# A change to a kernel

A Trainium2 kernel in Tile for eight cores. Each change is traced through the code before it is run; then its result is given, and at the end why.

## The inputs

From the reference program:

~~~python
D_MODEL = 1024
BATCH = 1
SEQ = 1024
DEPTH = 1
HEAD_DIM = 64
MIX_WIDTH = D_MODEL
A_WIDTH = MIX_WIDTH // 2
B_WIDTH = MIX_WIDTH - A_WIDTH
A_HEADS = A_WIDTH // HEAD_DIM
B_HEADS = B_WIDTH // (2 * HEAD_DIM)
DIL_PATTERNS = ((128, 1), (512, 4), (2048, 16))
BAND_BLOCK = 128
Q_BLOCK = 128
N_EXPERTS = 32
TOP_K = 4
D_FF = D_MODEL
SWIGLU_LIMIT = 7.0
SWIGLU_ALPHA = 1.702
MOE_BLOCK = 128
RMS_EPS = 1e-6
ATTN_SCALE = HEAD_DIM ** -0.5
IN_SIZES = (A_WIDTH, A_WIDTH, A_WIDTH, B_WIDTH, B_WIDTH, B_WIDTH)
IN_WIDTH = sum(IN_SIZES)
IN_SPLITS = tuple(int(v) for v in np.cumsum(IN_SIZES)[:-1])
kernel_name = 'hymba_style_dilated_diffattn_moe_block'
_drawn_inputs = setup_float32
def setup_float32(seed: int = 0) -> dict:
    key = jax.random.key(0)
    ks = jax.random.split(key, 24)
    def nrm(k, shape, scale):
        return jax.random.normal(k, shape, jnp.float32) * scale
    def gain(k, shape):
        return 1.0 + nrm(k, shape, 0.05)
    L = DEPTH
    return {
        'x': nrm(ks[0], (BATCH, SEQ, D_MODEL), 1.0),
        'c': nrm(ks[1], (BATCH, D_MODEL), 1.0),
        'w_ada': nrm(ks[2], (L, D_MODEL, 6 * D_MODEL), 0.5 * D_MODEL ** -0.5),
        'b_ada': nrm(ks[3], (L, 6 * D_MODEL), 0.02),
        'norm1_g': gain(ks[4], (L, D_MODEL)),
        'w_in': nrm(ks[5], (L, D_MODEL, IN_WIDTH), D_MODEL ** -0.5),
        'a_q_norm_g': gain(ks[6], (L, HEAD_DIM)),
        'a_k_norm_g': gain(ks[7], (L, HEAD_DIM)),
        'b_q_norm_g': gain(ks[8], (L, HEAD_DIM)),
        'b_k_norm_g': gain(ks[9], (L, HEAD_DIM)),
        'lambda_q1': nrm(ks[10], (L, HEAD_DIM), 0.1),
        'lambda_k1': nrm(ks[11], (L, HEAD_DIM), 0.1),
        'lambda_q2': nrm(ks[12], (L, HEAD_DIM), 0.1),
        'lambda_k2': nrm(ks[13], (L, HEAD_DIM), 0.1),
        'diff_norm_g': gain(ks[14], (L, 2 * HEAD_DIM)),
        'w_out': nrm(ks[15], (L, MIX_WIDTH, D_MODEL), MIX_WIDTH ** -0.5),
        'norm2_g': gain(ks[16], (L, D_MODEL)),
        'w_router': nrm(ks[17], (L, D_MODEL, N_EXPERTS), D_MODEL ** -0.5),
        'b_router': nrm(ks[18], (L, N_EXPERTS), 0.01),
        'w_gate_up': nrm(ks[19], (L, N_EXPERTS, D_MODEL, 2 * D_FF), D_MODEL ** -0.5),
        'b_gate_up': nrm(ks[20], (L, N_EXPERTS, 2 * D_FF), 0.01),
        'w_down': nrm(ks[21], (L, N_EXPERTS, D_FF, D_MODEL), D_FF ** -0.5),
        'b_down': nrm(ks[22], (L, N_EXPERTS, D_MODEL), 0.01),
    }
def setup_float32(seed=0):
    import zlib
    import numpy as np
    out = dict(_drawn_inputs(seed))
    spreads = {}
    factors = {'norm1_g': 3.248,
     'a_q_norm_g': 8.0,
     'a_k_norm_g': 8.0,
     'b_q_norm_g': 5.846,
     'b_k_norm_g': 5.38,
     'lambda_q1': 200.0,
     'lambda_q2': 72.592,
     'diff_norm_g': 4.256,
     'b_router': 15.411,
     'b_gate_up': 40.199,
     'b_down': 48.97,
     'norm2_g': 3.112,
     'lambda_k2': 8.0}
    for name, (base, spread) in spreads.items():
        noise = np.random.default_rng([zlib.crc32(name.encode()), seed]).standard_normal(out[name].shape)
        drawn = base * np.exp(spread * noise) if base else spread * noise
        out[name] = jnp.asarray(drawn.astype(out[name].dtype))
    for name, factor in factors.items():
        out[name] = (out[name] * factor).astype(out[name].dtype)
    return out
def setup_inputs():
    return {k: jnp.asarray(v).astype(jnp.bfloat16) for k, v in setup_float32(0).items()}
~~~

## The kernel

This version passes the check below. Parts that the changes do not touch are left out, as marked.

~~~python
import numpy as np
from concourse import mybir
import concourse.bass as bass
from concourse.kernels.custom_comms import mesh
G8 = [list(range(8))]
BF = mybir.dt.bfloat16
F16 = mybir.dt.float16
F32 = mybir.dt.float32
I32 = mybir.dt.int32
AF = mybir.ActivationFunctionType
OP = mybir.AluOpType
AX = mybir.AxisListType
# ... lines 13 to 23 left out
def host_tables():
# ... lines 25 to 35 left out
    for par in range(2):
        tb.append(caus(par * 128 + i[:, None] - (u[None, :] - 768)))
        tb2.append(np.stack([caus((par - k) * 128 + i[None, :] - i[:, None]) for k in range(2)], 1).reshape(128, 256))
    t["tabB"] = np.stack(tb).astype(np.float16)
    t["tab2B"] = np.stack(tb2).astype(np.float16)
    sl = []
    for r in range(8):
        sa = 2.0 ** -(r + 1)
        sb = 2.0 ** -(2 * (r // 2 + 1))
        sl.append(np.stack([sa * u, sb * u, sb * u])[None])
    t["slrow"] = np.stack(sl).astype(np.float16)
    t["identh"] = np.eye(128).astype(np.float16)
    tri = (i[:, None] < i[None, :]).astype(np.float16)
    t["tri"] = tri
    return t
def kernel(tc, ins, outs):
    nc = tc.nc
    out = outs[0]
    pid = nc.partition_id()
    par = pid % 2
    T = {k: nc.inline_tensor(v, name="ct_" + k) for k, v in host_tables().items()}
    import contextlib
    es = contextlib.ExitStack()
    with es:
        dp = es.enter_context(tc.tile_pool(name="dram", bufs=1, space=bass.MemoryType.DRAM))
        cp = es.enter_context(tc.sbuf_pool(name="const", bufs=1))
        wp = es.enter_context(tc.sbuf_pool(name="wts", bufs=1))
        pools = {}
        phase = contextlib.ExitStack()
        es.enter_context(phase)
        def set_psum(**kw):
            phase.close()
            for k, n in kw.items():
                pools[k] = phase.enter_context(tc.tile_pool(name="ps" + k, bufs=n, space=bass.MemoryType.PSUM, reuse_waits="tile"))
        def pA(shape, dt=F32):
            return pools["A"].tile(shape, dt, name="pa", tag="pa")
        def pB(shape, dt=F32):
# ... lines 73 to 81 stand in the diff
        part = dp.tile([1152, 1024], BF, name="part")
        gd = dp.tile([16, 128], F16, name="gd")
        identh = cp.tile([128, 128], F16, name="identh")
        identb = cp.tile([128, 128], BF, name="identb")
        tri = cp.tile([128, 128], F16, name="tri")
        eps = cp.tile([128, 1], F32, name="eps")
        ones16 = cp.tile([128, 128], F16, name="ones16")
        vrow = cp.tile([128, 128], BF, name="vrow")
        vcol = cp.tile([128, 32], F32, name="vcol")
        vc2 = cp.tile([128, 80], F32, name="vc2")
        gateB = cp.tile([128, 2, 1024], F16, name="gateB")
        x2 = cp.tile([128, 1024], F32, name="x2")
        modc = cp.tile([128, 48], F32, name="modc")
        G2 = cp.tile([128, 8], F32, name="G2")
# ... lines 96 to 108 stand in the diff
        nc.gpsimd.dma_start(out=vrow2[16:80, :], in_=ins["b_gate_up"][0].rearrange("e (a b) -> (e a) b", b=128))
        ap = es.enter_context(contextlib.ExitStack())
        at = ap.enter_context(tc.sbuf_pool(name="att", bufs=1))
        at2 = ap.enter_context(tc.sbuf_pool(name="att2", bufs=2))
        e0 = ap.enter_context(tc.sbuf_pool(name="xw", bufs=1))
        e1s = ap.enter_context(contextlib.ExitStack())
        e1 = e1s.enter_context(tc.sbuf_pool(name="early", bufs=1))
        wada = e1.tile([128, 8, 768], BF, name="wada", tag="r2")
        wsrc = ins["w_ada"][0].rearrange("(k p) n -> p k n", p=128)
        for h in range(2):
# ... lines 119 to 126 stand in the diff
        nc.sync.dma_start(out=wraw[:, :, 0:64], in_=wi[:, :, bass.ds(pid * 64, 64)])
        nc.sync.dma_start(out=wraw[:, :, 64:128], in_=wi[:, :, bass.ds(pid * 64 + 512, 64)])
        nc.sync.dma_start(out=wraw[:, :, 256:320], in_=wi[:, :, bass.ds(pid * 64 + 1024, 64)])
# ... lines 130 to 136 stand in the diff
        tabB = e1.tile([128, 1024], F16, name="tabB")
        tab2B = at.tile([128, 256], F16, name="tab2B")
        nc.sync.dma_start(out=tabA[:], in_=T["tabA"][:, :])
        nc.sync.dma_start(out=tab2A[:], in_=T["tab2A"][:, :])
        nc.sync.dma_start(out=tabB[:], in_=T["tabB"][bass.ds(par, 1), :, :].rearrange("o p n -> p (o n)"))
        nc.sync.dma_start(out=tab2B[:], in_=T["tab2B"][bass.ds(par, 1), :, :].rearrange("o p n -> p (o n)"))
        nc.sync.dma_start(out=tri[:], in_=T["tri"][:, :])
        gu_t, dn_t = {}, {}
        def load_gu(e, pool, tag):
            gu = pool.tile([128, 8, 2048], BF, name="gu", tag=tag)
            gs = ins["w_gate_up"][0, e].rearrange("(k p) n -> p k n", p=128)
            for h in range(4):
                nc.sync.dma_start(out=gu[:, 2 * h:2 * h + 2, :], in_=gs[:, 2 * h:2 * h + 2, :])
            gu_t[e] = gu
        def load_dn(e, pool, tag):
            dn = pool.tile([128, 8, 1024], BF, name="dn", tag=tag)
            ds_ = ins["w_down"][0, e].rearrange("(k p) n -> p k n", p=128)
# ... lines 154 to 161 stand in the diff
        brr = cp.tile([1, 32], BF, name="brr")
        nc.sync.dma_start(out=brr[:], in_=ins["b_router"][0:1, :])
        nc.sync.dma_start(out=bdn[:], in_=ins["b_down"][0])
# ... lines 165 to 178 stand in the diff
        V.reciprocal(sc[:], sc[:])
        V.tensor_tensor(out=sc[:], in0=sc[:], in1=vcol[:, 0:8], op=OP.mult)
        c2 = at.tile([128, 8, 2], F16, name="c2")
        V.tensor_copy(c2[:, :, 0], sc[:])
        V.tensor_tensor(out=c2[:, :, 1], in0=sc[:], in1=c2[:, :, 0], op=OP.subtract)
        pm = pB([128, 6, 2])
        for j in range(6):
            for k in range(8):
                mm(pm[:, j, :], lhsT=wada[:, k, j * 128:(j + 1) * 128], rhs=c2[:, k, :], start=(k == 0), stop=(k == 7))
        mloc = at.tile([128, 6], F32, name="mloc")
        V.tensor_reduce(out=mloc[:], in_=pm[:], axis=AX.X, op=OP.add)
        V.tensor_tensor(out=mloc[:], in0=mloc[:], in1=vcol[:, 24:30], op=OP.add)
        mesh.tile_mesh_allgather_device(tc, modc[:].rearrange("p (r f) -> p r f", r=8), mloc[:], "R p f -> S p R f", replica_groups=G8)
        mhalf = cp.tile([128, 8], F32, name="mhalf")
        V.memset(mhalf[:], -0.5)
        ssx = at.tile([128, 8], F32, name="ssx")
# ... lines 195 to 274 stand in the diff
            S.mul(vA[:, t, 0:64], pp[:, 256:320], rstd[:, t:t + 1])
            S.mul(vB[:, t, 0:128], pp[:, 320:448], rstd[:, t:t + 1])
            sq = at2.tile([128, 256], F32, name="sq", tag="sq")
            S.activation(sq[:], tq[:], AF.Square)
            yield
            s4 = at2.tile([128, 4], F32, name="s4", tag="s4")
            V.tensor_reduce(out=s4[:], in_=sq[:].rearrange("p (a b) -> p a b", b=64), axis=AX.X, op=OP.add)
# ... lines 282 to 290 stand in the diff
                nc.tensor.transpose(pt[:, j, :], qn[:, j * 64:(j + 1) * 64], identh[:])
            V.tensor_scalar_mul(qTa[0:64, tk], pt[:, 0, :], gq[0:64, 0:1])
# ... lines 293 to 303 stand in the diff
            S.activation(sq[:], tq[:], AF.Square)
            yield
            s4 = at2.tile([128, 2], F32, name="s4q", tag="s4q")
            V.tensor_reduce(out=s4[:], in_=sq[:].rearrange("p (a b) -> p a b", b=64), axis=AX.X, op=OP.add)
# ... lines 308 to 316 stand in the diff
                nc.tensor.transpose(pt[:, j, :], qn[:, j * 64:(j + 1) * 64], identh[:])
# ... lines 318 to 324 stand in the diff
                tab2 = lambda b: tab2A[:, (idx - b) * 128:(idx - b + 1) * 128]
            else:
                q = qTb[:, c, idx * 128:(idx + 1) * 128]
# ... lines 328 to 360 stand in the diff
                V.reciprocal(rc[:], po[:, 128:129])
                o0 = at2.tile([128, 128], F32, name="o0", tag="o0")
                V.scalar_tensor_tensor(out=o0[:], in0=po[:, 0:128], scalar=rc[:], in1=bvB[:], op0=OP.mult, op1=OP.add)
                pos[idx] = o0
                return
            o0 = pos[idx]
            rc = at2.tile([128, 1], F32, name="rc1", tag="rc1")
            V.reciprocal(rc[:], po[:, 128:129])
            V.tensor_tensor(out=rc[:], in0=rc[:], in1=nlam[:], op=OP.mult)
            od = at2.tile([128, 128], F32, name="od", tag="od")
            V.scalar_tensor_tensor(out=od[:], in0=po[:, 0:128], scalar=rc[:], in1=o0[:], op0=OP.mult, op1=OP.add)
            ss = at2.tile([128, 1], F32, name="ss", tag="ss")
            V.scalar_tensor_tensor(out=o0[:], in0=od[:], scalar=1.0 / 128, in1=od[:], op0=OP.mult, op1=OP.mult, accum_out=ss[:])
            rs = at2.tile([128, 1], F32, name="rs", tag="rs")
# ... lines 375 to 427 stand in the diff
        for k in range(8):
            mm(pr[:], lhsT=sh16[:, 8 + k:9 + k].to_broadcast([128, 128]), rhs=wr[:, k, :], start=(k == 0), stop=False)
        mm(pr[:], lhsT=ones16[0:1, :], rhs=brr[:], start=False, stop=True)
        rB = at.tile([128, 32], F32, name="rB")
        V.tensor_copy(rB[:], pr[:])
# ... lines 433 to 473 stand in the diff
        V.tensor_scalar_mul(nm[:], t8[:, 0:1], -1.0)
        ex = at.tile([128, 32], F32, name="ex")
        S.activation(ex[:], lg[:], AF.Exp, bias=nm[:])
        gt = cp.tile([128, 32], F32, name="gt")
        gs = at.tile([128, 1], F32, name="gs")
        V.scalar_tensor_tensor(out=gt[:], in0=lg[:], scalar=t8[:, 3:4], in1=ex[:], op0=OP.is_ge, op1=OP.mult, accum_out=gs[:])
        V.reciprocal(gs[:], gs[:])
        V.tensor_scalar_mul(gt[:], gt[:], gs[:])
        gall = cp.tile([128, 8, 32], F32, name="gall")
# ... lines 483 to 488 stand in the diff
        V.tensor_copy(gtT[:], pgt[:])
        pbd = pA([128, 1024])
        for h in range(2):
            mm(pbd[:, h * 512:(h + 1) * 512], lhsT=gtT[:], rhs=bdn[:, h * 512:(h + 1) * 512], start=True, stop=True)
        bt = e2.tile([128, 1024], F32, name="bt")
        V.tensor_tensor(out=bt[:], in0=pbd[:], in1=gateB[:, 1, :], op=OP.mult)
        V.tensor_tensor(out=base[:], in0=x2[:], in1=bt[:], op=OP.add)
        rt = e2
        Gm = rt.tile([128, 8, 4], F32, name="Gm")
        V.tensor_copy(Gm[:], gall[:, :, bass.ds(pid * 4, 4)])
        Mk = rt.tile([128, 8, 4], F16, name="Mk")
        V.tensor_scalar(Mk[:], Gm[:], 0.0, None, op0=OP.is_gt)
        pos = pB([128, 8, 4])
        mm(pos[:].rearrange("p a b -> p (a b)"), lhsT=tri[:], rhs=Mk[:].rearrange("p a b -> p (a b)"), start=True, stop=False)
        for r in range(7):
            mm(pos[:, r + 1:8, :], lhsT=ones16[:], rhs=Mk[:, r:r + 1, :].to_broadcast([128, 7 - r, 4]), start=False, stop=(r == 6))
        posi = rt.tile([128, 32], I32, name="posi")
        V.tensor_copy(posi[:], pos[:].rearrange("p a b -> p (a b)"))
        hii = rt.tile([128, 32], I32, name="hii")
        loi = rt.tile([128, 32], I32, name="loi")
# ... lines 509 to 515 stand in the diff
        tk1 = rt.tile([128, 8], F32, name="tk1")
        GP.iota(tk1[:], [[128, 8]], base=1, channel_multiplier=1, allow_small_or_imprecise_dtypes=True)
        tokM = rt.tile([128, 8, 4], F32, name="tokM")
        V.tensor_tensor(out=tokM[:], in0=Mk[:], in1=tk1[:].unsqueeze(2).to_broadcast([128, 8, 4]), op=OP.mult)
        hi1 = rt.tile([128, 32, 8], F16, name="hi1")
        V.tensor_tensor(out=hi1[:], in0=hif[:].unsqueeze(2).to_broadcast([128, 32, 8]),
                        in1=iotac[:, 0:8].unsqueeze(1).to_broadcast([128, 32, 8]), op=OP.is_equal)
        hv = rt.tile([128, 32, 2, 8], F16, name="hv")
# ... lines 524 to 531 stand in the diff
                mm(ptb[:, e, :, :].rearrange("p a b -> p (a b)"), lhsT=oh[:, r * 4 + e, :], rhs=hv[:, r * 4 + e, :, :].rearrange("p a b -> p (a b)"), start=(r == 0), stop=(r == 7))
        tb = rt.tile([128, 4, 2, 8], F32, name="tb")
        V.tensor_copy(tb[:], ptb[:])
        gslot = cp.tile([128, 4, 8], F32, name="gslot")
        V.tensor_copy(gslot[:], tb[:, :, 1, :])
        dummy = rt.tile([128, 1], F32, name="dummy")
        GP.iota(dummy[:], [[0, 1]], base=1025, channel_multiplier=1, allow_small_or_imprecise_dtypes=True)
        inv = rt.tile([128, 4, 8], F32, name="inv")
        V.tensor_scalar(inv[:], tb[:, :, 0, :], 0.5, dummy[:], op0=OP.is_lt, op1=OP.mult)
        V.tensor_tensor(out=inv[:], in0=inv[:], in1=tb[:, :, 0, :], op=OP.add)
        isc = cp.tile([128, 4, 8], I32, name="isc")
        V.tensor_scalar_add(isc[:], inv[:], -1.0)
        iga = cp.tile([128, 4, 8], I32, name="iga")
        V.tensor_scalar(iga[:], tb[:, :, 0, :], -1.0, 0.0, op0=OP.add, op1=OP.max)
        ap.close()
        mw = es.enter_context(tc.sbuf_pool(name="moew", bufs=1, reuse_waits="tile"))
        mp = es.enter_context(tc.sbuf_pool(name="moe", bufs=2, reuse_waits="tile"))
        load_dn(1, mw, "dn1")
        load_gu(2, mw, "gu2")
        load_dn(2, mw, "dn2")
        sh2 = modc
        for e in range(4):
            if e == 1:
                load_gu(3, wp, "gu0")
                load_dn(3, wp, "dn0")
            gu, dn = gu_t[e], dn_t[e]
            XT = mp.tile([128, 8, 256], F16, name="XT", tag="XT")
            for c in range(2):
                xg = mp.tile([128, 1024], F16, name="xg", tag="xg")
                GP.indirect_dma_start(out=xg[:], out_offset=None, in_=hall[:], in_offset=bass.IndirectOffsetOnAxis(ap=iga[:, e, c:c + 1], axis=0))
                px = pB([128, 8, 128], F16)
                for k in range(8):
                    nc.tensor.transpose(px[:, k, :], xg[:, k * 128:(k + 1) * 128], identh[:])
                for k in range(8):
                    V.tensor_scalar(XT[:, k, c * 128:(c + 1) * 128], px[:, k, :], G2[:, k:k + 1], modc[:, 24 + k:25 + k], op0=OP.mult, op1=OP.add)
            act = mp.tile([128, 8, 256], F16, name="act", tag="act")
            for m in range(8):
                pgu = pA([128, 2, 256])
                for h in range(2):
                    for k in range(8):
                        mm(pgu[:, h, :], lhsT=gu[:, k, h * 1024 + m * 128:h * 1024 + (m + 1) * 128], rhs=XT[:, k, :], start=(k == 0), stop=(k == 7))
                bg = vc2[:, 16 + e * 16 + m:17 + e * 16 + m]
                bu = vc2[:, 24 + e * 16 + m:25 + e * 16 + m]
                g = mp.tile([128, 256], F32, name="g", tag="g")
                V.tensor_scalar(g[:], pgu[:, 0, :], bg, 7.0, op0=OP.add, op1=OP.min)
                sg = mp.tile([128, 256], F32, name="sg", tag="sg")
                S.activation(sg[:], g[:], AF.Silu, scale=1.702)
                u = mp.tile([128, 256], F32, name="u", tag="u")
                V.tensor_scalar(u[:], pgu[:, 1, :], bu, 7.0, op0=OP.add, op1=OP.min)
                V.tensor_scalar(u[:], u[:], -7.0, 1.0, op0=OP.max, op1=OP.add)
                V.scalar_tensor_tensor(out=act[:, m, :], in0=u[:], scalar=1.0 / 1.702, in1=sg[:], op0=OP.mult, op1=OP.mult)
            for c in range(2):
                py = pA([128, 1024])
                for h in range(2):
                    for k in range(8):
                        mm(py[:, h * 512:(h + 1) * 512], lhsT=act[:, k, c * 128:(c + 1) * 128], rhs=dn[:, k, h * 512:(h + 1) * 512], start=(k == 0), stop=(k == 7))
                yb = mp.tile([128, 1024], BF, name="yb", tag="yb")
                V.scalar_tensor_tensor(out=yb[:], in0=py[:], scalar=gslot[:, e, c:c + 1], in1=gateB[:, 1, :], op0=OP.mult, op1=OP.mult)
                GP.indirect_dma_start(out=part[:], out_offset=bass.IndirectOffsetOnAxis(ap=isc[:, e, c:c + 1], axis=0), in_=yb[:], in_offset=None, compute_op=OP.add)
        rsum = mp.tile([128, 1024], BF, name="rsum", tag="xg")
        mesh.tile_mesh_reducescatter_device(tc, rsum[:], part[0:1024, :], "R (S p) n -> S p n", replica_groups=G8, op=OP.add)
        fin = mp.tile([128, 1024], BF, name="fin", tag="yb")
        V.tensor_tensor(out=fin[:], in0=rsum[:], in1=base[:], op=OP.add)
        fall = mw.tile([128, 8, 1024], BF, name="fall", tag="dn1")
        mesh.tile_mesh_allgather_device(tc, fall[:], fin[:], "R p f -> S p R f", replica_groups=G8)
        nc.sync.dma_start(out=out[0].rearrange("(r p) f -> p r f", p=128), in_=fall[:])
~~~

## The check

Each version is built for the chip and then run in the instruction-level simulator with its race detector on. The run must end, and the outputs must be finite and agree with the reference within bounds. A version can fail by a data race, a semaphore race, a deadlock, NaN or inf, wrong values, a read of memory that it has not written, or a refusal by the build. The simulator fills memory that was never written with NaN and refuses most reads of bytes that still belong to an earlier tile. Tile gives a tile its slot at its first write; tiles of one tag take their slots in the order in which the code first writes them, while other ready work may be reordered; a deadlock over slots is found when the kernel is built. The race detector takes semaphore waits and drains, with what follows from them, as order. Queue order serves between TensorE's matmuls and transposes, except in the row-tile case below; on another engine it does not order a compute instruction's write after an earlier compute instruction's read, whatever the distance. It also counts as data races, when nothing orders them, two engines on one PSUM bank and 32-partition quadrant, reads included; two matmuls from different row tiles of one tiling mode into one bank and quadrant; and two Pool instructions in which different Q7 cores both read or both write the same 16 partitions, the cores being counted from each operand's start partition. A wait on an engine's compute instruction covers its earlier compute instructions. Most reads of SBUF or PSUM bytes last written under another tensor's name are refused, padding included.

## Change 1, to the kernel above

~~~diff
--- before.py
+++ after.py
@@ -73,9 +73,11 @@
             return pools["B"].tile(shape, dt, name="pb", tag="pb")
         def pP(shape, dt=F32):
             return pools["P"].tile(shape, dt, name="pp", tag="pp")
+        def pS(shape, dt=F32):
+            return pools["S"].tile(shape, dt, name="psm", tag="psm")
         def pX(shape, dt=F32):
             return pools["X"].tile(shape, dt, name="px", tag="px")
-        set_psum(P=5, B=3)
+        set_psum(P=2, B=2, X=1, S=3)
         mm = nc.tensor.matmul
         V, S, GP = nc.vector, nc.scalar, nc.gpsimd
         hall = dp.tile([1024, 1024], F16, name="hall")
@@ -96,13 +98,12 @@
         iotac = cp.tile([128, 128], F16, name="iotac")
         V.memset(eps[:], 1e-6)
         V.memset(ones16[:], 1.0)
-        V.memset(vrow[:], 0.0)
         vrow2 = cp.tile([128, 128], BF, name="vrow2")
-        V.memset(vrow2[:], 0.0)
-        nc.scalar.dma_start(out=vrow[0:8, :], in_=ins["c"][0].rearrange("(a b) -> a b", b=128))
         nc.sync.dma_start(out=identh[:], in_=T["identh"][:, :])
+        nc.sync.dma_start(out=vrow[0:8, :], in_=ins["c"][0].rearrange("(a b) -> a b", b=128))
         for nm, r0, n in [("b_ada", 24, 6), ("norm1_g", 8, 8), ("norm2_g", 16, 8)]:
             nc.scalar.dma_start(out=vrow[r0:r0 + n, :], in_=ins[nm][0].rearrange("(a b) -> a b", b=128))
+        V.memset(vrow2[:], 0.0)
         nc.gpsimd.dma_start(out=vrow2[0:1, :], in_=ins["diff_norm_g"][0:1, :])
         for k, nm in enumerate(["a_q_norm_g", "a_k_norm_g", "b_q_norm_g", "b_k_norm_g", "lambda_q1", "lambda_k1", "lambda_q2", "lambda_k2"]):
             nc.gpsimd.dma_start(out=vrow2[1 + k:2 + k, 0:64], in_=ins[nm][0:1, :])
@@ -119,8 +120,7 @@
             nc.sync.dma_start(out=wada[:, 4 * h:4 * h + 4, :], in_=wsrc[:, 4 * h:4 * h + 4, :])
         xsb = e0.tile([128, 8, 1024], BF, name="xsb", tag="xw")
         xsrc = ins["x"][0].rearrange("(t p) d -> p t d", p=128)
-        for h in range(4):
-            nc.sync.dma_start(out=xsb[:, 2 * h:2 * h + 2, :], in_=xsrc[:, 2 * h:2 * h + 2, :])
+        nc.sync.dma_start(out=xsb[:, 0:2, :], in_=xsrc[:, 0:2, :])
         wraw = e1.tile([128, 8, 576], BF, name="wraw")
         wi = ins["w_in"][0].rearrange("(k p) n -> p k n", p=128)
         hB = pid // 2
@@ -130,7 +130,11 @@
         nc.sync.dma_start(out=wraw[:, :, 448:576], in_=wi[:, :, bass.ds(hB * 128 + 1536, 128)])
         nc.sync.dma_start(out=wraw[:, :, 128:256], in_=wi[:, :, bass.ds(hB * 128 + 2048, 128)])
         nc.sync.dma_start(out=wraw[:, :, 320:448], in_=wi[:, :, bass.ds(hB * 128 + 2560, 128)])
-        kT = at.tile([65, 3, 1024], F16, name="kT")
+        for h in range(1, 4):
+            nc.sync.dma_start(out=xsb[:, 2 * h:2 * h + 2, :], in_=xsrc[:, 2 * h:2 * h + 2, :])
+        kT = at.tile([128, 3, 1024], F16, name="kT")
+        V.memset(kT[64:128, :, :], 0.0)
+        V.memset(kT[96:97, :, :], 1.0)
         nc.sync.dma_start(out=kT[64:65, :, :], in_=T["slrow"][bass.ds(pid, 1), 0, :, :])
         tabA = at.tile([128, 1024], F16, name="tabA")
         tab2A = at.tile([128, 1024], F16, name="tab2A")
@@ -154,8 +158,6 @@
             for h in range(2):
                 nc.sync.dma_start(out=dn[:, 4 * h:4 * h + 4, :], in_=ds_[:, 4 * h:4 * h + 4, :])
             dn_t[e] = dn
-        wout = e0.tile([128, 8, 1024], BF, name="wout", tag="xw")
-        nc.sync.dma_start(out=wout[:], in_=ins["w_out"][0].rearrange("(k p) n -> p k n", p=128))
         bdn = cp.tile([32, 1024], BF, name="bdn")
         wr = cp.tile([128, 8, 32], BF, name="wr")
         nc.sync.dma_start(out=wr[:], in_=ins["w_router"][0].rearrange("(k p) n -> p k n", p=128))
@@ -165,14 +167,16 @@
         xmine = cp.tile([128, 1024], BF, name="xmine")
         nc.sync.dma_start(out=xmine[:], in_=ins["x"][0, bass.ds(pid * 128, 128), :])
         load_gu(0, wp, "gu0")
+        wout = e0.tile([128, 8, 1024], BF, name="wout", tag="xw")
+        nc.sync.dma_start(out=wout[:], in_=ins["w_out"][0].rearrange("(k p) n -> p k n", p=128))
         load_dn(0, wp, "dn0")
         load_gu(1, wp, "gu1")
         msch = contextlib.ExitStack()
         msch.enter_context(tc.manual_schedule(engines={ET.PE, ET.DVE, ET.Activation, ET.Pool}))
         V.tensor_copy(identb[:], identh[:])
-        pv = pB([128, 128], BF)
-        nc.tensor.transpose(pv[:], vrow[:], identb[:])
-        V.tensor_copy(vcol[:], pv[:, 0:32])
+        pv = pB([128, 30], BF)
+        nc.tensor.transpose(pv[:], vrow[0:30, :], identb[0:30, 0:30])
+        V.tensor_copy(vcol[:, 0:30], pv[:])
         sc = at.tile([128, 8], F32, name="sc")
         S.activation(sc[:], vcol[:, 0:8], AF.Exp, scale=-1.0)
         V.tensor_scalar_add(sc[:], sc[:], 1.0)
@@ -195,80 +199,99 @@
         rstd = at.tile([128, 8], F32, name="rstd")
         xT = e1.tile([128, 8, 1024], BF, name="xT")
         def xtile(t, both=True):
-            pt = pP([128, 8, 128], BF)
+            pt = pX([128, 8, 128], BF)
             for k in range(8):
                 nc.tensor.transpose(pt[:, k, :], xsb[:, t, k * 128:(k + 1) * 128], identb[:])
             jk = at2.tile([128, 1024], BF, name="jk", tag="jk")
             S.activation(jk[:], xsb[:, t, :], AF.Square, accum_out=ssx[:, t:t + 1])
-            if t % 2 == 0:
-                V.tensor_copy(xT[:, :, t * 128:(t + 1) * 128], pt[:])
-            else:
-                S.copy(xT[:, :, t * 128:(t + 1) * 128], pt[:])
+            V.tensor_copy(xT[:, :, t * 128:(t + 1) * 128], pt[:])
             GP.tensor_scalar(rstd[:, t:t + 1], ssx[:, t:t + 1], 1.0 / 1024, 1e-6, op0=OP.mult, op1=OP.add)
             GP.tensor_tensor(out=rstd[:, t:t + 1], in0=rstd[:, t:t + 1], in1=mhalf[:, 0:1], op=OP.pow)
-        for t in range(8):
-            xtile(t)
+        xtile(0)
+        xtile(1)
         G1 = at.tile([128, 8], F32, name="G1")
         V.scalar_tensor_tensor(out=G1[:], in0=modc[:, 8:16], scalar=1.0, in1=vcol[:, 8:16], op0=OP.add, op1=OP.mult)
         sh16 = at.tile([128, 16], F16, name="sh16")
         V.tensor_copy(sh16[:, 0:8], modc[:, 0:8])
         ws = e1.tile([128, 8, 576], F16, name="ws", tag="r2")
         for k in range(8):
-            if k % 4 == 3:
-                S.mul(ws[:, k, :], wraw[:, k, :], G1[:, k:k + 1])
-            else:
-                V.tensor_scalar_mul(ws[:, k, :], wraw[:, k, :], G1[:, k:k + 1])
+            V.tensor_scalar_mul(ws[:, k, :], wraw[:, k, :], G1[:, k:k + 1])
         bB = e1.tile([128, 576], F32, name="bB")
-        pb1 = pB([128, 448])
-        for k in range(8):
-            mm(pb1[:], lhsT=sh16[:, k:k + 1].to_broadcast([128, 128]), rhs=wraw[:, k, 0:448], start=(k == 0), stop=(k == 7))
-        S.copy(bB[:, 0:448], pb1[:])
-        pb2 = pB([128, 128])
-        for k in range(8):
-            mm(pb2[:], lhsT=sh16[:, k:k + 1].to_broadcast([128, 128]), rhs=wraw[:, k, 448:576], start=(k == 0), stop=(k == 7))
-        S.copy(bB[:, 448:576], pb2[:])
-        pv2 = pB([128, 128], BF)
-        nc.tensor.transpose(pv2[:], vrow2[:], identb[:])
-        V.tensor_copy(vc2[:], pv2[:, 0:80])
+        def setup1():
+            pb1 = pB([128, 448])
+            for k in range(8):
+                mm(pb1[:], lhsT=sh16[:, k:k + 1].to_broadcast([128, 128]), rhs=wraw[:, k, 0:448], start=(k == 0), stop=(k == 7))
+            S.copy(bB[:, 0:448], pb1[:])
+            pb2 = pB([128, 128])
+            for k in range(8):
+                mm(pb2[:], lhsT=sh16[:, k:k + 1].to_broadcast([128, 128]), rhs=wraw[:, k, 448:576], start=(k == 0), stop=(k == 7))
+            S.copy(bB[:, 448:576], pb2[:])
         gq = at.tile([128, 2], F32, name="gq")
-        V.scalar_tensor_tensor(out=gq[:, 0:1], in0=vc2[:, 1:2], scalar=8.0, in1=vc2[:, 2:3], op0=OP.mult, op1=OP.mult)
-        V.scalar_tensor_tensor(out=gq[:, 1:2], in0=vc2[:, 3:4], scalar=8.0, in1=vc2[:, 4:5], op0=OP.mult, op1=OP.mult)
         ones32 = at.tile([128, 128], F32, name="ones32")
-        GP.memset(ones32[:], 1.0)
         lp = at.tile([128, 2], F32, name="lp")
-        V.tensor_tensor(out=lp[:, 0:1], in0=vc2[:, 5:6], in1=vc2[:, 6:7], op=OP.mult)
-        V.tensor_tensor(out=lp[:, 1:2], in0=vc2[:, 7:8], in1=vc2[:, 8:9], op=OP.mult)
-        pl = pB([128, 2])
-        mm(pl[:], lhsT=ones32[:], rhs=lp[:], start=True, stop=True)
         le = at.tile([128, 2], F32, name="le")
-        S.activation(le[:], pl[:], AF.Exp)
         nlam = at.tile([128, 1], F32, name="nlam")
-        V.scalar_tensor_tensor(out=nlam[:], in0=le[:, 1:2], scalar=-0.2, in1=le[:, 0:1], op0=OP.add, op1=OP.subtract)
         bvA = at.tile([128, 64], F32, name="bvA")
-        GP.tensor_copy(bvA[:], bB[:, 256:320])
         bvB = at.tile([128, 128], F32, name="bvB")
-        V.scalar_tensor_tensor(out=bvB[:], in0=bB[:, 320:448], scalar=nlam[:], in1=bB[:, 320:448], op0=OP.mult, op1=OP.add)
-        qTa = at.tile([65, 1024], F16, name="qTa")
-        qTb = at.tile([65, 2, 512], F16, name="qTb")
+        mg = at.tile([128, 16], F32, name="mg")
+        gr = at.tile([16, 128], F16, name="gr")
+        identf = at.tile([128, 128], F32, name="identf")
+        def setup2():
+            pv2 = pB([128, 128], BF)
+            nc.tensor.transpose(pv2[:], vrow2[:], identb[:])
+            V.tensor_copy(vc2[:], pv2[:, 0:80])
+            V.scalar_tensor_tensor(out=gq[:, 0:1], in0=vc2[:, 1:2], scalar=8.0, in1=vc2[:, 2:3], op0=OP.mult, op1=OP.mult)
+            V.scalar_tensor_tensor(out=gq[:, 1:2], in0=vc2[:, 3:4], scalar=8.0, in1=vc2[:, 4:5], op0=OP.mult, op1=OP.mult)
+            GP.memset(ones32[:], 1.0)
+            V.tensor_tensor(out=lp[:, 0:1], in0=vc2[:, 5:6], in1=vc2[:, 6:7], op=OP.mult)
+            V.tensor_tensor(out=lp[:, 1:2], in0=vc2[:, 7:8], in1=vc2[:, 8:9], op=OP.mult)
+            pl = pB([128, 2])
+            mm(pl[:], lhsT=ones32[:], rhs=lp[:], start=True, stop=True)
+            S.activation(le[:], pl[:], AF.Exp)
+            V.scalar_tensor_tensor(out=nlam[:], in0=le[:, 1:2], scalar=-0.2, in1=le[:, 0:1], op0=OP.add, op1=OP.subtract)
+            GP.tensor_copy(bvA[:], bB[:, 256:320])
+            V.scalar_tensor_tensor(out=bvB[:], in0=bB[:, 320:448], scalar=nlam[:], in1=bB[:, 320:448], op0=OP.mult, op1=OP.add)
+            V.tensor_copy(identf[:], identh[:])
+            V.tensor_copy(mg[:, 0:8], modc[:, 16:24])
+            V.tensor_copy(mg[:, 8:16], modc[:, 40:48])
+            pg = pB([16, 128])
+            nc.tensor.transpose(pg[:], mg[:], identf[:])
+            V.tensor_copy(gr[:], pg[:])
+            nc.scalar.dma_start(out=gd[:], in_=gr[:])
+            nc.scalar.dma_start(out=gateB[:], in_=gd[:].rearrange("(o a) b -> o (a b)", o=1).to_broadcast([128, 2048]).rearrange("p (a b) -> p a b", a=2))
+            V.scalar_tensor_tensor(out=G2[:], in0=modc[:, 32:40], scalar=1.0, in1=vcol[:, 16:24], op0=OP.add, op1=OP.mult)
+            V.tensor_copy(sh16[:, 8:16], modc[:, 24:32])
+        qTa = at.tile([128, 1024], F16, name="qTa")
+        qTb = at.tile([128, 2, 512], F16, name="qTb")
         vA = at.tile([128, 8, 65], F16, name="vA")
         vB = at.tile([128, 8, 129], F16, name="vB")
+        GP.memset(qTa[64:128, :], 0.0)
+        GP.memset(qTb[64:128, :, :], 0.0)
         GP.memset(qTa[64:65, :], 1.0)
         GP.memset(qTb[64:65, :, :], 1.0)
         GP.memset(vA[:, :, 64:65], 1.0)
         GP.memset(vB[:, :, 128:129], 1.0)
         mx = at.tile([128, 16], F32, name="mx")
-        r16 = at.tile([128, 16], F16, name="r16")
-        send = at.tile([128, 8, 192], F16, name="send")
-        recv = at.tile([128, 8, 192], F16, name="recv")
+        rz = at.tile([128, 4, 97], F16, name="rz")
+        GP.memset(rz[:], 0.0)
+        sendA = at.tile([128, 8, 64], F16, name="sendA")
+        recvA = at.tile([128, 8, 64], F16, name="recvA")
+        sendB = at.tile([128, 8, 128], F16, name="sendB")
+        recvB = at.tile([128, 8, 128], F16, name="recvB")
         rstdq = at.tile([128, 4], F32, name="rstdq")
-        def xgen(t):
-            xtile(t)
-            yield
         def proj(t):
             tk = slice(t * 128, (t + 1) * 128)
+            yield
             pp = pP([128, 448])
             for k in range(8):
                 mm(pp[:], lhsT=xT[:, k, tk], rhs=ws[:, k, 0:448], start=(k == 0), stop=(k == 7))
+            yield
+            if t == 0:
+                setup1()
+            if t == 1:
+                setup2()
+            if t + 2 < 8:
+                xtile(t + 2)
             yield
             tq = at2.tile([128, 256], F32, name="tq", tag="tq")
             V.scalar_tensor_tensor(out=tq[:], in0=pp[:, 0:256], scalar=rstd[:, t:t + 1], in1=bB[:, 0:256], op0=OP.mult, op1=OP.add)
@@ -282,9 +305,11 @@
             GP.tensor_scalar_add(s4[:], s4[:], 64e-6)
             GP.tensor_tensor(out=s4[:], in0=s4[:], in1=mhalf[:, 0:4], op=OP.pow)
             yield
+            yield
             qn = at2.tile([128, 256], F16, name="qn", tag="qn")
             V.tensor_tensor(out=qn[:].rearrange("p (a b) -> p a b", b=64), in0=tq[:].rearrange("p (a b) -> p a b", b=64),
                             in1=s4[:].unsqueeze(2).to_broadcast([128, 4, 64]), op=OP.mult)
+            yield
             yield
             pt = pB([64, 4, 128], F16)
             for j in range(4):
@@ -293,11 +318,13 @@
             S.copy(kT[0:64, :, tk], pt[:, 1:4, :])
             yield
         def projq(s):
+            yield
             pp = pP([128, 128])
             for k in range(8):
                 mm(pp[:], lhsT=xT[:, k, bass.ds(par * 128 + s * 256, 128)], rhs=ws[:, k, 448:576], start=(k == 0), stop=(k == 7))
             GP.tensor_copy(rstdq[:, s:s + 1], rstd[:, bass.ds(par + 2 * s, 1)])
             yield
+            yield
             tq = at2.tile([128, 128], F32, name="tqq", tag="tqq")
             V.scalar_tensor_tensor(out=tq[:], in0=pp[:], scalar=rstdq[:, s:s + 1], in1=bB[:, 448:576], op0=OP.mult, op1=OP.add)
             sq = at2.tile([128, 128], F32, name="sqq", tag="sqq")
@@ -308,9 +335,11 @@
             GP.tensor_scalar_add(s4[:], s4[:], 64e-6)
             GP.tensor_tensor(out=s4[:], in0=s4[:], in1=mhalf[:, 0:2], op=OP.pow)
             yield
+            yield
             qn = at2.tile([128, 128], F16, name="qnq", tag="qnq")
             V.tensor_tensor(out=qn[:].rearrange("p (a b) -> p a b", b=64), in0=tq[:].rearrange("p (a b) -> p a b", b=64),
                             in1=s4[:].unsqueeze(2).to_broadcast([128, 2, 64]), op=OP.mult)
+            yield
             yield
             pt = pB([64, 2, 128], F16)
             for j in range(2):
@@ -318,7 +347,7 @@
             V.tensor_scalar_mul(qTb[0:64, :, s * 128:(s + 1) * 128], pt[:], gq[0:64, 1:2])
             yield
         pos = {}
-        def attend(kind, idx, c=0):
+        def attend(u, kind, idx, c=0):
             if kind == "A":
                 q = qTa[:, idx * 128:(idx + 1) * 128]
                 ki, nb, tab, col, vt, vw = 0, idx + 1, tabA[:, 896 - 128 * idx:1024], idx, vA, 65
@@ -328,33 +357,37 @@
                 ki, nb, tab, col, vt, vw = 1 + c, 2 * idx + 2, tabB[:, 768 - 256 * idx:1024], 8 + 2 * idx + c, vB, 129
                 tab2 = lambda b: tab2B[:, (b - 2 * idx) * 128:(b - 2 * idx + 1) * 128] if b >= 2 * idx else None
             n = nb * 128
-            p1 = pA([128, 1024])
+            yield
+            p1 = pA([128, 1024]) if nb > 4 else pS([128, 512])
             for c0 in range(0, n, 512):
                 w = min(512, n - c0)
                 mm(p1[:, c0:c0 + w], lhsT=q, rhs=kT[:, ki, c0:c0 + w], start=True, stop=True)
-            yield
             jk = at2.tile([128, 1024], BF, name="jk", tag="jk")
             V.tensor_tensor_reduce(out=jk[:, :n], in0=p1[:, :n], in1=tab, scale=1.0, scalar=-1e30, op0=OP.add, op1=OP.max, accum_out=mx[:, col:col + 1])
-            V.tensor_scalar_mul(r16[:, col:col + 1], mx[:, col:col + 1], -1.0)
-            yield
-            p2 = pX([128, 8, 128])
+            V.tensor_scalar_mul(rz[:, u % 4, 96:97], mx[:, col:col + 1], -1.0)
+            yield
+            yield
+            pr = pB([97, 128])
+            mm(pr[:], lhsT=rz[:, u % 4, :], rhs=identh[:], start=True, stop=True)
+            S.copy(q[96:97, :], pr[96:97, :])
+            yield
+            yield
+            p2 = pX([128, 8, 128]) if nb > 4 else pS([128, 4, 128])
             for b in range(nb):
                 m2 = tab2(b)
-                mm(p2[:, b, :], lhsT=kT[:, ki, b * 128:(b + 1) * 128], rhs=q, start=True, stop=False)
+                mm(p2[:, b, :], lhsT=kT[:, ki, b * 128:(b + 1) * 128], rhs=q, start=True, stop=(m2 is None))
                 if m2 is not None:
-                    mm(p2[:, b, :], lhsT=identh[:], rhs=m2, start=False, stop=False)
-                mm(p2[:, b, :], lhsT=r16[:, col:col + 1].to_broadcast([128, 128]), rhs=identh[:], start=False, stop=True)
+                    mm(p2[:, b, :], lhsT=identh[:], rhs=m2, start=False, stop=True)
             PT = at2.tile([128, 8, 128], F16, name="PT", tag="PT")
             S.activation(PT[:, :nb, :], p2[:, :nb, :], AF.Exp)
             yield
             po = pB([128, 129])
             for b in range(nb):
                 mm(po[:, :vw], lhsT=PT[:, b, :], rhs=vt[:, b, :], start=(b == 0), stop=(b == nb - 1))
-            yield
             if kind == "A":
                 rc = at2.tile([128, 1], F32, name="rc", tag="rc")
                 V.reciprocal(rc[:], po[:, 64:65])
-                V.scalar_tensor_tensor(out=send[:, idx, 0:64], in0=po[:, 0:64], scalar=rc[:], in1=bvA[:], op0=OP.mult, op1=OP.add)
+                V.scalar_tensor_tensor(out=sendA[:, idx, :], in0=po[:, 0:64], scalar=rc[:], in1=bvA[:], op0=OP.mult, op1=OP.add)
                 return
             if c == 0:
                 rc = at2.tile([128, 1], F32, name="rc0", tag="rc0")
@@ -375,53 +408,59 @@
             GP.tensor_scalar_add(ss[:], ss[:], 1e-6)
             GP.tensor_tensor(out=rs[:], in0=ss[:], in1=mhalf[:, 0:1], op=OP.pow)
             yield
-            GP.tensor_scalar_mul(send[:, 2 * idx, 64:192], od[:], rs[:])
-            V.tensor_scalar_mul(send[:, 2 * idx + 1, 64:192], od[:], rs[:])
-        def run(tasks):
-            active = []
-            while tasks or active:
-                for g in list(active):
-                    if next(g, "end") == "end":
-                        active.remove(g)
-                if tasks:
-                    g = tasks.pop(0)
-                    next(g)
-                    active.append(g)
-        st1 = []
+            S.mul(sendB[:, 2 * idx, :], od[:], rs[:])
+            V.tensor_scalar_mul(sendB[:, 2 * idx + 1, :], od[:], rs[:])
+        def run(s1, s2):
+            done, active = set(), []
+            while s1 or s2 or active:
+                if s1:
+                    active.append(s1.pop(0))
+                if s2 and all(d in done for d in s2[0][2]):
+                    active.append(s2.pop(0))
+                for _ in range(3):
+                    for g in list(active):
+                        if next(g[1], "end") == "end":
+                            active.remove(g)
+                            done.add(g[0])
+        st1, st2 = [], []
         for t in range(8):
-            st1.append(proj(t))
+            st1.append((("P", t), proj(t)))
             if t % 2:
-                st1.append(projq(t // 2))
-        run(st1)
-        set_psum(A=1, X=2, B=2)
-        st2 = []
-        for t in range(8):
-            st2.append(attend("A", t))
+                st1.append((("Q", t // 2), projq(t // 2)))
+        u = 0
+        for t in range(4):
+            st2.append((("A", t), attend(u, "A", t), [("P", t)]))
+            u += 1
             if t % 2:
                 for c in range(2):
-                    st2.append(attend("B", t // 2, c))
-        run(st2)
+                    st2.append((("B", t // 2, c), attend(u, "B", t // 2, c), [("P", t), ("Q", t // 2)]))
+                    u += 1
+        run(st1, st2)
+        set_psum(A=1, X=2, B=2)
         e1s.close()
         e2 = ap.enter_context(tc.sbuf_pool(name="late", bufs=1, reuse_waits="tile"))
+        woutS = e2.tile([128, 8, 1024], F16, name="woutS")
+        for k in range(8):
+            GP.tensor_tensor(out=woutS[:, k, :], in0=wout[:, k, :], in1=gateB[:, 0, :], op=OP.mult)
+        st2 = []
+        for t in range(4, 8):
+            st2.append((("A", t), attend(u, "A", t), []))
+            u += 1
+        def a2aA():
+            yield
+            mesh.tile_mesh_alltoall_device(tc, recvA[:], sendA[:], "R p S f -> S p R f", replica_groups=G8)
+        for t in range(2, 4):
+            for c in range(2):
+                st2.append((("B", t, c), attend(u, "B", t, c), []))
+                u += 1
+        st2.insert(7, (("a2aA",), a2aA(), []))
+        run([], st2)
+        mesh.tile_mesh_alltoall_device(tc, recvB[:], sendB[:], "R p S f -> S p R f", replica_groups=G8)
         zt = e2.tile([128, 1024], BF, name="zt")
         V.memset(zt[:], 0.0)
         nc.sync.dma_start(out=part[:].rearrange("(a p) n -> p a n", p=128), in_=zt[:].unsqueeze(1).to_broadcast([128, 9, 1024]))
-        V.scalar_tensor_tensor(out=G2[:], in0=modc[:, 32:40], scalar=1.0, in1=vcol[:, 16:24], op0=OP.add, op1=OP.mult)
-        V.tensor_copy(sh16[:, 8:16], modc[:, 24:32])
         set_psum(A=2, B=4)
         msch.close()
-        mesh.tile_mesh_alltoall_device(tc, recv[:], send[:], "R p S f -> S p R f", replica_groups=G8)
-        pg = pB([16, 128])
-        identf = e2.tile([128, 128], F32, name="identf")
-        V.tensor_copy(identf[:], identh[:])
-        mg = at.tile([128, 16], F32, name="mg")
-        V.tensor_copy(mg[:, 0:8], modc[:, 16:24])
-        V.tensor_copy(mg[:, 8:16], modc[:, 40:48])
-        nc.tensor.transpose(pg[:], mg[:], identf[:])
-        gr = at.tile([16, 128], F16, name="gr")
-        V.tensor_copy(gr[:], pg[:])
-        nc.scalar.dma_start(out=gd[:], in_=gr[:])
-        nc.scalar.dma_start(out=gateB[:], in_=gd[:].rearrange("(o a) b -> o (a b)", o=1).to_broadcast([128, 2048]).rearrange("p (a b) -> p a b", a=2))
         wrs = at.tile([128, 8, 32], F16, name="wrs")
         V.tensor_tensor(out=wrs[:], in0=wr[:], in1=G2[:].unsqueeze(2).to_broadcast([128, 8, 32]), op=OP.mult)
         pr = pB([128, 32])
@@ -433,41 +472,49 @@
         dg = at.tile([128, 1], F32, name="dg")
         V.tensor_scalar_mul(dg[:], vc2[:, 0:1], 0.8)
         oT = e2.tile([128, 8, 128], F16, name="oT")
-        ra4 = e2.tile([128, 4, 128], F16, name="ra4")
-        S.copy(ra4[:].rearrange("p a b -> p (a b)").rearrange("p (r f) -> p r f", f=64), recv[:, :, 0:64])
+        pmx = pA([128, 1024])
         ptA = pB([128, 4, 128], F16)
         for j in range(4):
-            nc.tensor.transpose(ptA[:, j, :], ra4[:, j, :], identh[:])
+            nc.tensor.transpose(ptA[:, j, :], recvA[:, 2 * j:2 * j + 2, :].rearrange("p a b -> p (a b)"), identh[:])
         V.tensor_copy(oT[:, 0:4, :], ptA[:])
+        for h in range(2):
+            hs = slice(h * 512, (h + 1) * 512)
+            mm(pmx[:, hs], lhsT=identb[:], rhs=xmine[:, hs], start=True, stop=False)
+            for k in range(4):
+                mm(pmx[:, hs], lhsT=oT[:, k, :], rhs=woutS[:, k, hs], start=False, stop=False)
         rb4 = e2.tile([128, 4, 128], F16, name="rb4")
-        V.tensor_copy(rb4[:].unsqueeze(2), recv[:, :, 64:192].rearrange("p (h two) d -> p h two d", two=2)[:, :, bass.ds(par, 1), :])
+        V.tensor_copy(rb4[:].unsqueeze(2), recvB[:].rearrange("p (h two) d -> p h two d", two=2)[:, :, bass.ds(par, 1), :])
         ptB = pB([128, 4, 128], F16)
         for j in range(4):
             nc.tensor.transpose(ptB[:, j, :], rb4[:, j, :], identh[:])
         V.tensor_scalar_mul(oT[:, 4:8, :], ptB[:], dg[:])
-        pmx = pA([128, 1024])
+        xh = e2.tile([128, 1024], F16, name="xh")
+        s2 = e2.tile([128, 2], F32, name="s2")
         for h in range(2):
-            for k in range(8):
-                mm(pmx[:, h * 512:(h + 1) * 512], lhsT=oT[:, k, :], rhs=wout[:, k, h * 512:(h + 1) * 512], start=(k == 0), stop=(k == 7))
-        V.tensor_tensor(out=x2[:], in0=pmx[:], in1=gateB[:, 0, :], op=OP.mult)
-        V.tensor_tensor(out=x2[:], in0=x2[:], in1=xmine[:], op=OP.add)
-        s2 = at.tile([128, 1], F32, name="s2")
-        jk = at2.tile([128, 1024], BF, name="jk", tag="jk")
-        S.activation(jk[:], x2[:], AF.Square, accum_out=s2[:])
-        V.tensor_scalar(s2[:], s2[:], 1.0 / 1024, 1e-6, op0=OP.mult, op1=OP.add)
-        GP.tensor_tensor(out=s2[:], in0=s2[:], in1=mhalf[:, 0:1], op=OP.pow)
+            hs = slice(h * 512, (h + 1) * 512)
+            for k in range(4, 8):
+                mm(pmx[:, hs], lhsT=oT[:, k, :], rhs=woutS[:, k, hs], start=False, stop=(k == 7))
+            V.tensor_copy(xh[:, hs], pmx[:, hs])
+            jk = at2.tile([128, 1024], BF, name="jk", tag="jk")
+            S.activation(jk[:, 0:512], pmx[:, hs], AF.Square, accum_out=s2[:, h:h + 1])
+        rs2 = e2.tile([128, 1], F32, name="rs2")
+        GP.tensor_tensor(out=rs2[:], in0=s2[:, 0:1], in1=s2[:, 1:2], op=OP.add)
+        GP.tensor_scalar(rs2[:], rs2[:], 1.0 / 1024, 1e-6, op0=OP.mult, op1=OP.add)
+        GP.tensor_tensor(out=rs2[:], in0=rs2[:], in1=mhalf[:, 0:1], op=OP.pow)
+        hT = e2.tile([128, 8, 128], F16, name="hT")
+        for h in range(2):
+            pth = pB([128, 4, 128], F16)
+            for k in range(4):
+                kk = h * 4 + k
+                nc.tensor.transpose(pth[:, k, :], xh[:, kk * 128:(kk + 1) * 128], identh[:])
+            (V.tensor_copy if h == 0 else S.copy)(hT[:, 4 * h:4 * h + 4, :], pth[:])
         hn = e2.tile([128, 1024], F16, name="hn")
-        V.tensor_scalar_mul(hn[:], x2[:], s2[:])
-        hT = e2.tile([128, 8, 128], F16, name="hT")
-        pth = pB([128, 8, 128], F16)
-        for k in range(8):
-            nc.tensor.transpose(pth[:, k, :], hn[:, k * 128:(k + 1) * 128], identh[:])
-        V.tensor_copy(hT[:], pth[:])
+        V.tensor_scalar_mul(hn[:], xh[:], rs2[:])
         plg = pB([128, 32])
         for k in range(8):
             mm(plg[:], lhsT=hT[:, k, :], rhs=wrs[:, k, :], start=(k == 0), stop=(k == 7))
         lg = at.tile([128, 32], F32, name="lg")
-        V.tensor_tensor(out=lg[:], in0=plg[:], in1=rB[:], op=OP.add)
+        V.scalar_tensor_tensor(out=lg[:], in0=plg[:], scalar=rs2[:], in1=rB[:], op0=OP.mult, op1=OP.add)
         t8 = at.tile([128, 8], F32, name="t8")
         V.max(t8[:], lg[:])
         nm = at.tile([128, 1], F32, name="nm")
@@ -483,6 +530,7 @@
         mesh.tile_mesh_allgather_device(tc, gall[:], gt[:], "R p f -> S p R f", replica_groups=G8)
         mesh.tile_mesh_allgather_device(tc, hall[:], hn[:], "R p f -> S (R p) f", replica_groups=G8)
         base = x2
+        S.copy(x2[:], pmx[:])
         pgt = pB([32, 128])
         nc.tensor.transpose(pgt[:], gt[:], identf[:])
         gtT = at.tile([32, 128], F16, name="gtT")
@@ -509,7 +557,7 @@
         V.tensor_scalar(hii[:], posi[:], 7, None, op0=OP.arith_shift_right)
         V.tensor_scalar(loi[:], posi[:], 127, None, op0=OP.bitwise_and)
         hif = rt.tile([128, 32], F32, name="hif")
-        lof = rt.tile([128, 32], F32, name="lof")
+        lof = rt.tile([128, 32], F16, name="lof")
         V.tensor_copy(hif[:], hii[:])
         V.tensor_copy(lof[:], loi[:])
         GP.iota(iotac[:], [[1, 128]], base=0, channel_multiplier=0, allow_small_or_imprecise_dtypes=True)
@@ -524,8 +572,9 @@
         V.tensor_tensor(out=hv[:, :, 0, :], in0=hi1[:], in1=tokM[:].rearrange("p a b -> p (a b)").unsqueeze(2).to_broadcast([128, 32, 8]), op=OP.mult)
         V.tensor_tensor(out=hv[:, :, 1, :], in0=hi1[:], in1=Gm[:].rearrange("p a b -> p (a b)").unsqueeze(2).to_broadcast([128, 32, 8]), op=OP.mult)
         oh = rt.tile([128, 32, 128], F16, name="oh")
-        for j in range(32):
-            V.tensor_scalar(oh[:, j, :], iotac[:], lof[:, j:j + 1], None, op0=OP.is_equal)
+        for j in range(0, 32, 16):
+            V.tensor_tensor(out=oh[:, j:j + 16, :], in0=lof[:, j:j + 16].unsqueeze(2).to_broadcast([128, 16, 128]),
+                            in1=iotac[:].unsqueeze(1).to_broadcast([128, 16, 128]), op=OP.is_equal)
         ptb = pB([128, 4, 2, 8])
         for e in range(4):
             for r in range(8):
~~~

### Trace

1. Hunks in order.
- PSUM pools become P=2, B=2, X=1, S=3, with a new tag `psm`.
- The `vrow` memset goes, and the `c` DMA moves to sync.
- The `xsb` load is split.
- `kT` grows to 128 rows, with zeros and a row of ones at 96.
- The `wout` DMA moves after `gu0`.
- `pv` shrinks to 30 columns.
- `xtile` uses `pX`, and setup moves into `setup1`/`setup2`.
- `qTa`/`qTb` grow to 128 rows; `rz`, `sendA/B` and `recvA/B` are new.
- Projection and attention are interleaved by `run(s1, s2)`.
- `e1s.close()` moves ahead of the second half of attention, and `woutS` is new in `e2`.
- There are two all-to-alls, a residual inside `pmx`, and `xh`/`rs2` replace the normalised `hn` as router input.
- `lof` becomes F16, and `oh` is built in two instructions.

2. `vrow` without its memset: rows written are 0:8 (`c`), 8:16, 16:24 and 24:30. The transpose reads `vrow[0:30, :]` with `identb[0:30, 0:30]`, and `vcol[:, 0:30]` is written. Printed reads are 0:8, 8:16, 16:24 and 24:30. No unwritten byte is read.

3. Banks, first half. `pp` is 448×4 = 1792 B, one bank, times 2. B is one bank, times 2. `pt = pX([128, 8, 128], BF)` is 2048 B, one bank. S at 512 F32 is one bank, times 3. The sum is 8. Would any unit ask for two banks or for pool A? Units are A0..A3 (nb 1..4) and B0, B1 (nb 2, 4), so `nb > 4` is never true. Second half: A 4..7 has nb 5..8 and B 2,3 has nb 6, 8. All take `pA` and `pX` at two banks each: 2 + 4 + 2 = 8, and `pS` is not called. Later A=2, B=4 is 4 + 4 = 8.

4. `run` by hand. Round 0: P0 runs segments 0, 1, 2 (pp, then `setup1` and `xtile(2)`). Round 1: P0 runs 3, 4, 5; P1 runs 0, 1, 2 with `setup2` and `xtile(3)` in pass 3. Round 2: P0 runs 6, 7, 8 and reads `gq`, set in round 1; Q0 starts. `bB` is written in round 0 and first read in round 1. Round 3: P2 reads xT tile 2, written in round 0. Q1 reads tiles 2 or 3, written by P0 and P1. The last, `xtile(7)`, comes in P5, ahead of P7. Every read follows its write in code order.

5. Slots under the fixed engine order: can a second holder block? `pp` is written in pass 2 and last read in pass 1 of the next round, so two slots suffice. B, S, X and A tiles are written and consumed inside one segment. `PT` is written in pass 3 and read in pass 1 of the next round, one per round, with two slots. `tq` and `s4` span one round boundary, and their readers come earlier in the loop than the next writer. No circular wait.

6. `wout` shares tag `xw` with `xsb`. It is first written after all `xsb` reads, the last in P5's `xtile(7)`. The reads of tiles 2 to 7 now stand behind `ws` and so behind the first all-gather. Could the DMA block that gather? It is not ready until `xsb` is released, SP is outside `manual_schedule`, and other ready work may be scheduled around it. Nothing on the path to `xtile(7)` reads `wout`, `dn0` or `gu1`.

7. The new maximum path. `rz[:, u % 4, 96:97]` holds -max and columns 0:96 hold zeros. `pr = rz.T @ identh` puts -max in row 96. ScalarE copies partition 96 to `q[96:97, :]`, and `kT` row 96 is 1. In the first product that q row is still 0 from `GP.memset(qTa[64:128, :], 0.0)`, so the maximum is taken without it. Each unit owns its own q columns. `kT` row 64 holds the slopes and q row 64 holds ones; rows 65..95 and 97..127 are zero. The sum equals the old one with the same F16 rounding of the maximum. The two Pool memsets on `qTa` start at the same partition 64, so the same core serves the shared rows.

8. `p2`: each b opens with `start=True` and finishes before the next b. The Trainium skill's PSUM page says a start clears bits of the whole bank, not data, so closed groups keep their sums. `stop=(m2 is None)` closes unmasked blocks.

9. `e1s.close()` now precedes A4..A7 and B2, B3. Which e1 tiles are still read? `xT`, `ws`, `wraw` and `bB` are finished. `tabB = e1.tile([128, 1024], F16, name="tabB")` is not: `tabB[:, 768 - 256 * idx:1024]` is read for idx 2 and 3 by four units after the close. This is a real lifetime question.

10. Following it by address, if e1 lays tiles out in call order: tag r2 is 0..12288, `wraw` to 21504, `tabB` 21504..23552, `xT` to 39936, `bB` to 42240. In e2, `woutS` is 0..16384, `zt` to 18432, `oT` to 20480, `rb4` to 21504, `xh` 21504..23552. So during the four late reads only `woutS` has been written, over r2 and part of `wraw`; `zt` follows the attention. The first tile over `tabB` would be `xh`. It reads `pmx`, which needs `recvB`, which needs every `sendB`, hence every late `tabB` read. With that layout the reads still get `tabB`'s own bytes, and the later write is ordered by waits.

11. Could the wait for `tabB` close a cycle? A tile's release depends on all its accessors, and e2 has `reuse_waits="tile"`, so `woutS` waits only for the tiles under it. If the wait were for the whole pool, Pool would hold `woutS` until B3's read, while B2's `rs` stands behind it on Pool, and a deadlock would follow. The printed argument points to tile waits. A refusal of use after close is not shown by any line.

12. Space, in bytes: wp 81920, e0 16384, e2 42880 (above e1's 42240), const about 16928, att about 28768, att2 about 18368. The total is about 205250 against about 212800, so it fits.

13. All-to-all A: `st2.insert(7, ...)` places it in round 7. A7 starts in round 3 and ends in round 5, so `sendA` is fully written. `recvA[:, 2j:2j+2, :]` merges to 128 contiguous columns, replacing `ra4`. `recvB` keeps the `(h two)` pick by `par`.

14. Tail. `pmx` has one start per half, each half its own bank, with identity×`xmine` as the residual. Since `woutS` carries `gateB[:, 0, :]`, `pmx` equals the old `x2`. DVE and ScalarE both read one `pmx` bank; Tile orders same-bank pairs within a tensor. `lg = plg * rs2 + rB` equals normalising first. `x2` is written by `S.copy` before `base` is read. `lof` in F16 holds 0..127 exactly.

15. Weighing: arithmetic, bank counts, slots, space and write-before-read all close. The riskiest access is the late `tabB` read after `e1s.close()`. It closes by the offsets in step 10 and by `reuse_waits="tile"`. If it did not, a slot deadlock or a refused read would come first. The forecast leans narrowly to a pass.

Verdict before the run: it passes the check (chance of passing: 54 in 100).

### Result

The version deadlocked.

~~~text
concourse.bass_interp.DeadlockException: Deadlock detected!
Tile gu_1872 (needed by I-1873, InstDMACopy from kernel.py::153) is waiting for a slot of tag 'gu0' of pool 'wts' (bufs=1); all of that tag's slots are held by gu_204.
Tile dn_1877 (needed by I-1878, InstDMACopy from kernel.py::159) is waiting for a slot of tag 'dn0' of pool 'wts' (bufs=1); all of that tag's slots are held by dn_211.
If the tiles on a line above must be live at the same time, raise bufs= for their tag or give some of them another tag.
Core 0, ins I-1030, BassTilePoolBoundary (release boundary of pool early) from kernel.py::440 deadlocked waiting for instruction I-1300, InstCustomDveAnt from kernel.py::366 to complete in instruction I-1030
Core 0, ins I-1030, BassTilePoolBoundary (release boundary of pool early) from kernel.py::440 deadlocked waiting for instruction I-2788, BassTileRelease from test.py::544 to start in instruction I-1030
Core 0, ins I-1031, BassTilePoolBoundary (alloc boundary of pool late) from kernel.py::441 deadlocked waiting for instruction I-1030, BassTilePoolBoundary (release boundary of pool early) from kernel.py::440 to start in instruction I-1031
Core 0, ins I-1035, InstTensorTensor from kernel.py::444 deadlocked waiting for instruction I-1031, BassTilePoolBoundary (alloc boundary of pool late) from kernel.py::441 to complete in instruction I-1035
Core 0, ins I-1036, InstTensorTensor from kernel.py::444 deadlocked waiting for instruction I-1031, BassTilePoolBoundary (alloc boundary of pool late) from kernel.py::441 to complete in instruction I-1036
Core 0, ins I-1036, InstTensorTensor from kernel.py::444 deadlocked waiting for instruction I-1035, InstTensorTensor from kernel.py::444 to start in instruction I-1036
Core 0, ins I-1037, InstTensorTensor from kernel.py::444 deadlocked waiting for instruction I-1036, InstTensorTensor from kernel.py::444 to start in instruction I-1037
Core 0, ins I-1038, InstTensorTensor from kernels/tile_own_77c3156
~~~

## Trying a fix

Step 9 found the late `tabB` reads; step 11 described the cycle. I-1030, the release of `early` (line 440), waits for I-1300, line 366's reduction, and I-1031 holds `woutS` on Pool, ahead of B2's `rs`. The `gu0` and `dn0` waits follow. `tabB` belongs in `at`.

~~~diff
--- before.py
+++ after.py
@@ -139,5 +139,5 @@
         tabA = at.tile([128, 1024], F16, name="tabA")
         tab2A = at.tile([128, 1024], F16, name="tab2A")
-        tabB = e1.tile([128, 1024], F16, name="tabB")
+        tabB = at.tile([128, 1024], F16, name="tabB")
         tab2B = at.tile([128, 256], F16, name="tab2B")
         nc.sync.dma_start(out=tabA[:], in_=T["tabA"][:, :])
~~~

With `tabB` in `at`, every remaining tile of `early` has its last use before the close, so I-1030 can complete before `woutS`. Pool `att` grows by 2048 bytes and the total of step 12 becomes about 207298 of about 212800, since `late` still exceeds `early`. The deadlock may have hidden a race around the all-to-all now issued inside the manual schedule, or a value error in the new maximum row. These leave moderate risk. Chance of passing: 77 in 100.

The patched version passed the check.

The pass confirms that, with `tabB` in `at`, the build orders the whole program, and that neither feared second fault, a race around the all-to-all or a value error, shows in the check. The patch cures the fault for the check and keeps the change, giving up 2048 bytes of room until `ap.close()`. Reads of `tabB` were the only late ones from `early`. The patched version was not run on a chip.

## Why change 1 failed

The message gives the rule: closing a pool sets a release boundary that waits for every use of its tiles, and the alloc boundary of the next pool on its bytes waits for that. Work that those uses need must not stand behind the new pool's work on a manually ordered engine. Before the change `e1s.close()` followed `run(st2)`, so each `tabB` read had been issued.

On a chip. The build stops while the instructions are being ordered, so no program exists and nothing reaches a chip.

The trace in hindsight. Step 9 found the right line, and step 11 wrote the right cycle but dropped it with "The printed argument points to tile waits". That read `reuse_waits="tile"` on `late` as governing how `early` is released. It was not checked how `early` itself is released.

Step 10's addresses recount correctly, but which tile overlays `tabB` does not decide the wait. Step 15 repeats the same closure. Step 5's "No circular wait" holds at most for the slots it counted.

The evidence before the run was four late `tabB` readers after the close, and Pool work from `late` placed ahead of B2's `rs`. The last reader, in the second unit of B3, stands on DVE behind `V.tensor_scalar_mul(sendB[:, 2 * idx + 1, :], od[:], rs[:])` of B2, which needs that `rs`. The pass of the patched version shows that steps 9 and 11 together held the whole fault.

To carry over. When a change closes a pool before some readers of its tiles are issued, list those readers and test whether work in the pool opened next stands, on a manually ordered engine, ahead of what they depend on. `reuse_waits="tile"` on the new pool did not reduce that wait to the overlapped tiles in this case.
